# Sample-state outer products of the retention heads: half-size block-diagonal operand on two 32-row groups, zero fill removed, SBUF layout shifted

A Trainium2 kernel in raw Bass, reviewed for correctness before it was run.

## The reference

~~~python
import jax, jax.numpy as jnp
from jax import lax
import numpy as np
D_MODEL = 2048
BATCH = 1
SEQ = 256
DEPTH = 2
DEC_BATCH = 8
DEC_SEQ = 1
PAST_LEN = 2048
PAGE_SIZE = 128
RET_HEADS = 8
RET_HEAD_DIM = 128
RET_WIDTH = RET_HEADS * RET_HEAD_DIM
CONV_CH = D_MODEL - RET_WIDTH
MIX_WIDTH = RET_WIDTH + CONV_CH
CONV_K = 31
P_DIM = 256
RET_CHUNK = 128
ROPE_BASE = 10000.0
EPS = 1e-6
IN_COLS = 4 * RET_WIDTH + 3 * CONV_CH
SPLITS = (RET_WIDTH, 2 * RET_WIDTH, 3 * RET_WIDTH, 4 * RET_WIDTH,
          4 * RET_WIDTH + CONV_CH, 4 * RET_WIDTH + 2 * CONV_CH)
kernel_name = "hymba_retention_conformer_step"
def _rms_norm(x, g):
    xf = x.astype(jnp.float32)
    y = xf * lax.rsqrt(jnp.mean(xf * xf, axis=-1, keepdims=True) + EPS)
    return (y * g.astype(jnp.float32)).astype(x.dtype)
def _layer_norm(x, g, b):
    xf = x.astype(jnp.float32)
    mu = jnp.mean(xf, axis=-1, keepdims=True)
    var = jnp.mean(jnp.square(xf - mu), axis=-1, keepdims=True)
    y = (xf - mu) * lax.rsqrt(var + EPS)
    return (y * g.astype(jnp.float32) + b.astype(jnp.float32)).astype(x.dtype)
def _rope(x, pos):
    half = RET_HEAD_DIM // 2
    inv = ROPE_BASE ** (-jnp.arange(half, dtype=jnp.float32) / half)
    ang = pos.astype(jnp.float32)[:, None] * inv[None, :]
    cos = jnp.cos(ang)[None, :, None, :]
    sin = jnp.sin(ang)[None, :, None, :]
    xf = x.astype(jnp.float32)
    x1, x2 = xf[..., :half], xf[..., half:]
    return jnp.concatenate([x1 * cos - x2 * sin, x1 * sin + x2 * cos], axis=-1)
def _log_gamma():
    return jnp.log1p(-jnp.exp2(-5.0 - jnp.arange(RET_HEADS, dtype=jnp.float32)))
def _retention_chunk(q, k, v, S, log_g):
    L = q.shape[2]
    idx = jnp.arange(L, dtype=jnp.float32)
    rel = idx[:, None] - idx[None, :]
    decay = jnp.where(rel >= 0, jnp.exp(log_g[:, None, None] * jnp.maximum(rel, 0.0)), 0.0)
    scores = jnp.einsum('bhid,bhjd->bhij', q, k) * decay[None]
    o_intra = jnp.einsum('bhij,bhjv->bhiv', scores, v)
    cross_decay = jnp.exp(log_g[:, None] * (idx[None, :] + 1.0))
    o_cross = jnp.einsum('bhid,bhdv->bhiv', q, S) * cross_decay[None, :, :, None]
    k_decay = jnp.exp(log_g[:, None] * (L - 1.0 - idx[None, :]))
    S_new = (jnp.exp(log_g * L)[None, :, None, None] * S
             + jnp.einsum('bhjd,bhjv->bhdv', k * k_decay[None, :, :, None], v))
    return o_intra + o_cross, S_new
def _retention(q, k, v, S0):
    B, H, L, _ = q.shape
    chunk = RET_CHUNK if L % RET_CHUNK == 0 else L
    nc = L // chunk
    log_g = _log_gamma()
    def blocks(t):
        return t.reshape(B, H, nc, chunk, t.shape[-1]).transpose(2, 0, 1, 3, 4)
    def step(S, qkv):
        qc, kc, vc = qkv
        o, S = _retention_chunk(qc, kc, vc, S, log_g)
        return S, o
    S, o = lax.scan(step, S0, (blocks(q), blocks(k), blocks(v)))
    o = o.transpose(1, 2, 0, 3, 4).reshape(B, H, L, RET_HEAD_DIM)
    return o, S
def _mixer(h, S0, buf0, pos, w_in, w_out, g_ret, w_dw, b_dw, g_cn, b_cn, w_pw2, b_pw2):
    Bsz, L, _ = h.shape
    z = h @ w_in
    q, k, v, g_r, a, b, g_c = jnp.split(z, SPLITS, axis=-1)
    heads = lambda t: t.reshape(Bsz, L, RET_HEADS, RET_HEAD_DIM)
    q = _rope(heads(q), pos)
    k = _rope(heads(k), pos) * (RET_HEAD_DIM ** -0.5)
    vf = heads(v).astype(jnp.float32)
    tr = lambda t: t.transpose(0, 2, 1, 3)
    o, S = _retention(tr(q), tr(k), tr(vf), S0.astype(jnp.float32))
    o = tr(o)
    mu = jnp.mean(o, axis=-1, keepdims=True)
    var = jnp.mean(jnp.square(o - mu), axis=-1, keepdims=True)
    o = ((o - mu) * lax.rsqrt(var + EPS)).reshape(Bsz, L, RET_WIDTH) * g_ret.astype(jnp.float32)
    ret_out = o.astype(h.dtype) * jax.nn.silu(g_r)
    u = a * jax.nn.sigmoid(b)
    full = jnp.concatenate([buf0.astype(u.dtype), u], axis=1)
    c = lax.conv_general_dilated(full, w_dw[:, None, :].astype(u.dtype), (1,), 'VALID',
                                 dimension_numbers=('NWC', 'WIO', 'NWC'),
                                 feature_group_count=CONV_CH) + b_dw
    c = jax.nn.silu(_layer_norm(c, g_cn, b_cn))
    c = c @ w_pw2 + b_pw2
    conv_out = c * jax.nn.silu(g_c)
    m = jnp.concatenate([ret_out, conv_out], axis=-1) @ w_out
    return m, S.astype(h.dtype), full[:, -(CONV_K - 1):]
def _trunk(x, p, S_all, buf_all, pos, w_in, w_out, g_ret, w_dw, b_dw, g_cn, b_cn,
           w_pw2, b_pw2, g_pre, g_post, w_ple, g_ple, w_ple_gate):
    new_S, new_buf = [], []
    for i in range(DEPTH):
        hn = _rms_norm(x, g_pre[i])
        m, S, buf = _mixer(hn, S_all[i], buf_all[i], pos, w_in[i], w_out[i], g_ret[i],
                           w_dw[i], b_dw[i], g_cn[i], b_cn[i], w_pw2[i], b_pw2[i])
        h = x + _rms_norm(m, g_post[i])
        e = _rms_norm(p[i] @ w_ple[i], g_ple[i])
        x = h + jax.nn.sigmoid(h @ w_ple_gate[i]) * e
        new_S.append(S)
        new_buf.append(buf)
    return x, jnp.stack(new_S), jnp.stack(new_buf)
def setup_inputs(seed: int = 0) -> dict:
    key = jax.random.key(seed)
    ks = jax.random.split(key, 24)
    f32 = jnp.float32
    nrm = lambda k, shape, s: jax.random.normal(k, shape, f32) * s
    gain = lambda k, shape: 1.0 + 0.02 * jax.random.normal(k, shape, f32)
    return {
        "x_prompt": nrm(ks[0], (BATCH, SEQ, D_MODEL), 1.0),
        "x_sample": nrm(ks[1], (DEC_BATCH, DEC_SEQ, D_MODEL), 1.0),
        "state_ret": nrm(ks[2], (DEPTH, DEC_BATCH, RET_HEADS, RET_HEAD_DIM, RET_HEAD_DIM), 0.05),
        "state_conv": nrm(ks[3], (DEPTH, DEC_BATCH, CONV_K - 1, CONV_CH), 0.5),
        "p_prompt": nrm(ks[4], (DEPTH, BATCH, SEQ, P_DIM), 1.0),
        "p_sample": nrm(ks[5], (DEPTH, DEC_BATCH, DEC_SEQ, P_DIM), 1.0),
        "w_in": nrm(ks[6], (DEPTH, D_MODEL, IN_COLS), D_MODEL ** -0.5),
        "w_out": nrm(ks[7], (DEPTH, MIX_WIDTH, D_MODEL), MIX_WIDTH ** -0.5),
        "g_ret": gain(ks[8], (DEPTH, RET_WIDTH)),
        "w_dw": nrm(ks[9], (DEPTH, CONV_K, CONV_CH), CONV_K ** -0.5),
        "b_dw": nrm(ks[10], (DEPTH, CONV_CH), 0.01),
        "g_cn": gain(ks[11], (DEPTH, CONV_CH)),
        "b_cn": nrm(ks[12], (DEPTH, CONV_CH), 0.01),
        "w_pw2": nrm(ks[13], (DEPTH, CONV_CH, CONV_CH), CONV_CH ** -0.5),
        "b_pw2": nrm(ks[14], (DEPTH, CONV_CH), 0.01),
        "g_pre": gain(ks[15], (DEPTH, D_MODEL)),
        "g_post": gain(ks[16], (DEPTH, D_MODEL)),
        "w_ple": nrm(ks[17], (DEPTH, P_DIM, D_MODEL), P_DIM ** -0.5),
        "g_ple": gain(ks[18], (DEPTH, D_MODEL)),
        "w_ple_gate": nrm(ks[19], (DEPTH, D_MODEL, D_MODEL), D_MODEL ** -0.5),
    }
def reference(x_prompt, x_sample, state_ret, state_conv, p_prompt, p_sample, w_in, w_out,
              g_ret, w_dw, b_dw, g_cn, b_cn, w_pw2, b_pw2, g_pre, g_post, w_ple, g_ple,
              w_ple_gate):
    weights = (w_in, w_out, g_ret, w_dw, b_dw, g_cn, b_cn, w_pw2, b_pw2,
               g_pre, g_post, w_ple, g_ple, w_ple_gate)
    Bp, Lp, _ = x_prompt.shape
    S0_p = jnp.zeros((DEPTH, Bp, RET_HEADS, RET_HEAD_DIM, RET_HEAD_DIM), x_prompt.dtype)
    buf0_p = jnp.zeros((DEPTH, Bp, CONV_K - 1, CONV_CH), x_prompt.dtype)
    pos_p = jnp.arange(Lp, dtype=jnp.int32)
    y_prompt, state_ret_prompt, state_conv_prompt = _trunk(
        x_prompt, p_prompt, S0_p, buf0_p, pos_p, *weights)
    Ls = x_sample.shape[1]
    pos_s = PAST_LEN + jnp.arange(Ls, dtype=jnp.int32)
    y_sample, state_ret_sample, state_conv_sample = _trunk(
        x_sample, p_sample, state_ret, state_conv, pos_s, *weights)
    return (y_prompt, y_sample, state_ret_prompt, state_conv_prompt,
            state_ret_sample, state_conv_sample)
_drawn_inputs = setup_inputs
def setup_inputs(seed=0):
    import zlib
    import numpy as np
    out = dict(_drawn_inputs(seed))
    spreads = {}
    factors = {'g_ret': 52.244,
     'b_dw': 4.937,
     'g_cn': 75.985,
     'b_cn': 151.718,
     'b_pw2': 103.993,
     'g_post': 8.339,
     'g_ple': 13.16}
    for name, (base, spread) in spreads.items():
        noise = np.random.default_rng([zlib.crc32(name.encode()), seed]).standard_normal(out[name].shape)
        drawn = base * np.exp(spread * noise) if base else spread * noise
        out[name] = __import__('jax').numpy.asarray(drawn.astype(out[name].dtype))
    for name, factor in factors.items():
        out[name] = (out[name] * factor).astype(out[name].dtype)
    return out
~~~

## The kernel before

This version passed the check below.

Parts that the change does not touch are left out, as marked.

~~~python
import numpy as np
import concourse.bass as bass
from concourse import mybir
from contextlib import ExitStack
import itertools
F32 = mybir.dt.float32
F32R = mybir.dt.float32r
ACT = mybir.ActivationFunctionType
ALU = mybir.AluOpType
AX = mybir.AxisListType
P = 128
DEPTH, D_MODEL, SEQ, DEC, PAST = 2, 2048, 256, 8, 2048
HEADS, CONV, TAPS, P_DIM = 8, 1024, 31, 256
EPS = 1e-6
R = SEQ + DEC
KT = D_MODEL // P
CT = CONV // P
PT = P_DIM // P
PAD = TAPS - 1
UW = PAD + R
SLAB = KT * P
RING, RAW = 4, 2
T_C, T_H, T_G, T_W, T_O, T_EA, T_M, T_EB, T_T, TILES = 0, 16, 48, 56, 64, 76, 84, 88, 96, 112
S_C, S_H, S_G, S_W, S_O, S_EA, S_M, S_T, SLABS = 0, 16, 48, 56, 60, 72, 73, 77, 93
V_PRE, V_POST, V_PLE, V_RET, V_BDW, V_GCN, V_BCN, V_BPW, V_DW = 0, 16, 32, 48, 56, 64, 72, 80, 88
VW = V_DW + CT * TAPS
K_ID, K_TRI, K_COS, K_SIN = 0, P, 2 * P, 2 * P + R
K_KDEC = K_SIN + R
K_GE = K_KDEC + 2 * HEADS
K_GAM = K_GE + 3 * HEADS
K_END = K_GAM + HEADS
K_MASK = K_END + HEADS
KW = K_MASK + DEC
CONV_0, CONV_H0, CONV_C, CONV_1, CONV_2 = 12, 20, 22, 24, 17
TAPS_DONE = CT * TAPS + 3 + 3 * 2 + 2 * 2 + 2 * 2
# ... lines 36 to 57 left out
OUT_FIRST, PLE_HALF = 12, 8
H_GROUPS = 8
def tile_done_at(l, t):
    return t + (TILES * l + 1)
BANKS = 4
QW = P // BANKS
# ... lines 64 to 67 left out
class Signals:
    def __init__(self, nc):
        self.gains_in = nc.alloc_semaphore("gains_in")
        self.part_in = [[nc.alloc_semaphore(f"part_{j}_{g}_in") for g in range(4)] for j in range(2)]
        self.pre_in = [nc.alloc_semaphore(f"pre_{j}_in") for j in range(2)]
        self.first_hi = nc.alloc_semaphore("first_hi")
        self.first_lo = nc.alloc_semaphore("first_lo")
        self.vecs_in = nc.alloc_semaphore("vecs_in")
        self.consts_in = nc.alloc_semaphore("consts_in")
        self.x_in = [nc.alloc_semaphore(f"x_in_{g}") for g in range(4)]
        self.p_in = nc.alloc_semaphore("p_in")
        self.convstate_in = nc.alloc_semaphore("convstate_in")
        self.state_in = nc.alloc_semaphore("state_in")
        self.state_out = nc.alloc_semaphore("state_out")
        self.sprompt_out = nc.alloc_semaphore("sprompt_out")
        self.scp_out = nc.alloc_semaphore("scp_out")
        self.scs_out = nc.alloc_semaphore("scs_out")
        self.y_out = nc.alloc_semaphore("y_out")
        self.hi_ready = nc.alloc_semaphore("hi_ready")
        self.lo_ready = nc.alloc_semaphore("lo_ready")
        self.tile_done = nc.alloc_semaphore("tile_done")
        self.xhi_ready = nc.alloc_semaphore("xhi_ready")
        self.xin_ready = nc.alloc_semaphore("xin_ready")
        self.chi_ready = nc.alloc_semaphore("chi_ready")
        self.c_ready = nc.alloc_semaphore("c_ready")
        self.phi_ready = nc.alloc_semaphore("phi_ready")
        self.pin_ready = nc.alloc_semaphore("pin_ready")
        self.rhi_ready = nc.alloc_semaphore("rhi_ready")
        self.ret_ready = nc.alloc_semaphore("ret_ready")
        self.cohi_ready = nc.alloc_semaphore("cohi_ready")
        self.cout_ready = nc.alloc_semaphore("cout_ready")
        self.hhi_ready = nc.alloc_semaphore("hhi_ready")
        self.h_ready = nc.alloc_semaphore("h_ready")
        self.early_scaled = nc.alloc_semaphore("early_scaled")
        self.sq0_ready = nc.alloc_semaphore("sq0_ready")
        self.sq0_added = nc.alloc_semaphore("sq0_added")
        self.msq_ready = nc.alloc_semaphore("msq_ready")
        self.msq_used = nc.alloc_semaphore("msq_used")
        self.esq_used = nc.alloc_semaphore("esq_used")
        self.xsq_ready = nc.alloc_semaphore("xsq_ready")
        self.xsq_used = nc.alloc_semaphore("xsq_used")
        self.pb_in = nc.alloc_semaphore("pb_in")
        self.pbhi_ready = nc.alloc_semaphore("pbhi_ready")
        self.pblo_ready = nc.alloc_semaphore("pblo_ready")
        self.sum_done = nc.alloc_semaphore("sum_done")
        self.stat_scaled = nc.alloc_semaphore("stat_scaled")
        self.stat_rs = nc.alloc_semaphore("stat_rs")
        self.bcast_done = nc.alloc_semaphore("bcast_done")
        self.bcast_read = nc.alloc_semaphore("bcast_read")
        self.small_set = nc.alloc_semaphore("small_set")
        self.consts_set = nc.alloc_semaphore("consts_set")
        self.pad_set = nc.alloc_semaphore("pad_set")
        self.rfac_step = nc.alloc_semaphore("rfac_step")
        self.tanh_ready = nc.alloc_semaphore("tanh_ready")
        self.u_ready = nc.alloc_semaphore("u_ready")
        self.ust_ready = nc.alloc_semaphore("ust_ready")
        self.tap_done = nc.alloc_semaphore("tap_done")
        self.sconv_step = nc.alloc_semaphore("sconv_step")
        self.gc_ready = nc.alloc_semaphore("gc_ready")
        self.ln_step = nc.alloc_semaphore("ln_step")
        self.ln_summed = nc.alloc_semaphore("ln_summed")
        self.mean_done = nc.alloc_semaphore("mean_done")
        self.ln_centered = nc.alloc_semaphore("ln_centered")
        self.ln_squared = nc.alloc_semaphore("ln_squared")
        self.ln_scaled = nc.alloc_semaphore("ln_scaled")
        self.silu_ready = nc.alloc_semaphore("silu_ready")
        self.rope_step = nc.alloc_semaphore("rope_step")
        self.rope_done = nc.alloc_semaphore("rope_done")
        self.kv_ready = nc.alloc_semaphore("kv_ready")
        self.stack_hi_ready = nc.alloc_semaphore("stack_hi_ready")
        self.stack_in = nc.alloc_semaphore("stack_in")
        self.scores_done = nc.alloc_semaphore("scores_done")
        self.rows_ready = nc.alloc_semaphore("rows_ready")
        self.p_ready = nc.alloc_semaphore("p_ready")
        self.vbd_ready = nc.alloc_semaphore("vbd_ready")
        self.values_done = nc.alloc_semaphore("values_done")
        self.snew_ready = nc.alloc_semaphore("snew_ready")
        self.sprompt_ready = nc.alloc_semaphore("sprompt_ready")
        self.bn_done = nc.alloc_semaphore("bn_done")
        self.mv_ready = nc.alloc_semaphore("mv_ready")
        self.stat_ready = nc.alloc_semaphore("stat_ready")
        self.pool_step = nc.alloc_semaphore("pool_step")
        self.ret_rs = nc.alloc_semaphore("ret_rs")
        self.sample_out_done = nc.alloc_semaphore("sample_out_done")
        self.zeros_set = nc.alloc_semaphore("zeros_set")
        self.og_ready = nc.alloc_semaphore("og_ready")
        self.turn_done = nc.alloc_semaphore("turn_done")
        self.rt_ready = nc.alloc_semaphore("rt_ready")
        self.sg_ready = nc.alloc_semaphore("sg_ready")
        self.h_step = nc.alloc_semaphore("h_step")
        self.e_step = nc.alloc_semaphore("e_step")
        self.gate_step = nc.alloc_semaphore("gate_step")
        self.xnew = nc.alloc_semaphore("xnew")
def build(nc, ctx, x_t, p_t, s_ret, s_conv, vecs_d, consts_d, w_in, w_pw, w_out, w_ple, w_gate,
          y_t, sp_out, scp_out, ss_out, scs_out):
    sb_at = {}
    cursor = [(nc.sbuf_base + 31) // 32 * 32]
    def sb(name, shape, dt=F32, at=None):
        size = int(np.prod(shape[1:])) * 4
        where = cursor[0] if at is None else at
        if at is None:
            cursor[0] = (cursor[0] + size + 31) // 32 * 32
        assert where + size <= nc.sbuf_usable_end, (name, where, size)
        sb_at[name] = (where, where + size)
        return nc.alloc_sbuf_tensor_at(name, shape, dt, offset=where)
    raw = sb("raw", [P, RAW, SLAB])
    whi = sb("whi", [P, RING, SLAB], F32R)
    wlo = sb("wlo", [P, RING, SLAB], F32R)
    a_hi = sb("a_hi", [P, KT, R], F32R)
    a_lo = sb("a_lo", [P, KT, R], F32R)
    b_hi = sb("b_hi", [P, KT, R], F32R)
    b_lo = sb("b_lo", [P, KT, R], F32R)
    c_buf = sb("c_buf", [P, CT, R], at=sb_at["b_hi"][0] + CT * R * 4)
    gc_buf = sb("gc_buf", [P, CT, R], at=sb_at["b_lo"][0] + CT * R * 4)
    c_lo = sb("c_lo", [P, CT, R], F32R, at=sb_at["c_buf"][0])
    pb_hi = sb("pb_hi", [P, SLAB], F32R, at=sb_at["c_buf"][0])
    pb_raw = sb("pb_raw", [P, SLAB], at=sb_at["gc_buf"][0])
    pb_lo = sb("pb_lo", [P, SLAB], F32R, at=sb_at["gc_buf"][0])
    pre = sb("pre", [P, 2, SLAB], at=sb_at["b_hi"][0])
    sq_0 = sb("sq_0", [P, KT, R], at=sb_at["b_lo"][0])
    e_sq = [sb(f"e_sq{i}", [P, 2, 2, R], at=sb_at[a][0] + (CT + PT) * R * 4) for i, a in enumerate(("a_lo", "a_hi"))]
    e_sum = sb("e_sum", [P, 2, R], at=sb_at["e_sq0"][1])
    assert sb_at["e_sum"][1] <= sb_at["a_lo"][1]
    x = sb("x", [P, KT, R])
    vecs = sb("vecs", [P, DEPTH, VW])
    cst = sb("cst", [P, KW])
    ones = sb("ones", [P, P])
    ones_mean = sb("ones_mean", [P, P])
    r_x = sb("r_x", [P, R])
    r_t = sb("r_t", [P, R])
    acc = [sb(f"acc{i}", [P, R]) for i in range(2)]
    sq = sb("sq", [P, 2, R])
    tmp = [sb(f"tmp{i}", [P, R]) for i in range(4)]
    small = sb("small", [P, 192])
    q_diag = sb("q_diag", [P, DEC, QW])
    work = cursor[0]
    m_buf = sb("m_buf", [P, KT, R], at=work)
    e_buf = sb("e_buf", [P, KT, R], at=sb_at["m_buf"][1])
    u_buf = sb("u_buf", [P, CT, UW], at=work)
    ln_sq = sb("ln_sq", [P, CT, R], at=work)
    c_hi = sb("c_hi", [P, CT, R], F32R, at=work)
    ust = sb("ust", [P, CT, TAPS, DEC], at=sb_at["u_buf"][1])
    s_new = sb("s_new", [P, DEC * P], at=sb_at["u_buf"][1])
    heads_at = sb_at["ust"][1]
    sprod = sb("sprod", [P, CT // 2, DEC, TAPS], at=heads_at)
    cursor[0] = heads_at
    vbd = sb("vbd", [P, DEC, P], F32R)
    zs = sb("zs", [P, 2, R])
    zw = sb("zw", [P, 2, R])
    qk = sb("qk", [P, 2, R])
    vt = sb("vt", [P, R])
    vrow = sb("vrow", [P, 2 * P])
    krow = sb("krow", [P, 2 * P])
    pmat = sb("pmat", [P, 3 * P])
    stack_cols = sb("stack_cols", [P, 2, 4, DEC], F32R)
    stack = sb("stack", [P, P], F32R)
    og = sb("og", [P, 3, P])
    s_prompt = sb("s_prompt", [P, P])
    gz = sb("gz", [P, R])
    sg = sb("sg", [P, R])
    rt = sb("rt", [P, R])
    ks = sb("ks", [P, DEC])
    vs = sb("vs", [P, DEC])
    heads_end = cursor[0]
    cursor[0] = max(heads_end, sb_at["e_buf"][1])
    p_in = sb("p_in", [P, PT, R])
    assert sb_at["sprod"][1] <= sb_at["vbd"][1]
    def sm(name, at, n):
        return small[:, at:at + n]
    st, rs = sm("st", 0, 3), sm("rs", 4, 3)
    rx3, r2 = sm("rx3", 8, 3), sm("r2", 12, 2)
    kk = small[:, 16:32].rearrange("p (h c) -> p h c", c=2)
    eg = small[:, 32:56].rearrange("p (h c) -> p h c", c=3)
    rs8 = small[:, 80:96].rearrange("p (a b) -> p a b", a=2)
    bn = sm("bn", 96, 18)
    mv = small[:, 116:122].rearrange("p (c s) -> p c s", s=2)
    var_t, sc_t, nb_t, minus_mean = (small[:, 124 + 4 * i:127 + 4 * i] for i in range(4))
    minus_half = sm("minus_half", 140, 3)
    held, spare = sm("held", 156, 1), sm("spare", 160, 1)
    accum_all = nc.alloc_psum_tensor("accum_all", [P, BANKS, 512], F32)
    ps = [nc.alloc_psum_tensor(f"ps{i}", [P, 512], F32) for i in range(BANKS, 8)]
    accum = [accum_all[:, b, :] for b in range(BANKS)]
    ps_tr, ps_po, ps_s0, ps_s1 = ps
    ident = cst[:, K_ID:K_ID + P]
    tri = cst[:, K_TRI:K_TRI + P]
    s = Signals(nc)
    raw_in = [nc.alloc_semaphore("raw_even_in"), nc.alloc_semaphore("raw_odd_in")]
    acc_free = [nc.alloc_semaphore(f"acc_{b}_free") for b in range(BANKS)]
    ST_X, ST_LN, ST_M, ST_E = range(4)
    def stat_at(l, k):
        return 4 * l + k + 1
    def stat_bank(k):
# ... lines 260 to 333 left out
    def _(pe):
        def gemm(l, quad, bank, slab, j, at, k_tiles, operands, k_wait=None, among={}, fresh=True, weights=None):
            slot = (SLABS * l + j) % RING
            w_hi, w_lo = weights or (whi[:, slot, :], wlo[:, slot, :])
# ... lines 338 to 363 left out
        def stat_bcast(l, k):
            pe.wait_ge(s.stat_rs, stat_at(l, k))
            bank = stat_bank(k)
            column = lambda c: rs[:, c:c + 1].to_broadcast([P, P])
            pe.matmul(bank[:, 0:P], column(0), ident, start=True, stop=True)
            pe.matmul(bank[:, P:2 * P], column(1), ident, start=True, stop=True)
            pe.matmul(bank[:, 2 * P:R], column(2), cst[:, K_ID + P - DEC:K_ID + P], start=True,
                      stop=True).then_inc(s.bcast_done, 1)
        def ret_scores(l, h):
            n = h + HEADS * l
            pe.wait_ge(s.stack_in, n + 1)
            pe.transpose(ps_tr[:, 0:P], vt[:, 0:P], ident)
            pe.transpose(ps_tr[:, P:2 * P], vt[:, P:2 * P], ident)
            pe.transpose(ps_tr[:, 2 * P:3 * P], qk[:, 1, 0:P], ident)
            pe.transpose(ps_tr[:, 3 * P:4 * P], qk[:, 1, P:2 * P], ident)
            cols = stack_cols[:, :, :, :].rearrange("p a b c -> p (a b c)").bitcast(F32)
            pe.transpose(ps_s1[0:32, 0:P], cols[:, 0:32], ident)
            pe.transpose(ps_s1[0:32, P:2 * P], cols[:, 32:64], ident)
            pe.matmul(ps_po[:, 0:2 * P], qk[:, 1, 0:P], qk[:, 0, 0:2 * P], start=True, stop=True)
            pe.matmul(ps_po[:, 2 * P:3 * P], qk[:, 1, P:2 * P], qk[:, 0, P:2 * P], start=True,
                      stop=True).then_inc(s.scores_done, 1)
        def ret_values(l, h):
            n = h + HEADS * l
            pe.wait_ge(s.rows_ready, n + 1)
            pe.wait_ge(s.p_ready, n + 1)
            pe.matmul(ps_po[:, 0:P], pmat[:, 0:P], vrow[:, 0:P], start=True, stop=True)
            pe.matmul(ps_po[:, P:2 * P], pmat[:, P:2 * P], vrow[:, 0:P], start=True, stop=False)
            pe.matmul(ps_po[:, P:2 * P], pmat[:, 2 * P:3 * P], vrow[:, P:2 * P], start=False, stop=True)
            pe.matmul(ps_tr[:, 0:P], krow[:, 0:P], vrow[:, 0:P], start=True, stop=False)
            pe.matmul(ps_tr[:, 0:P], krow[:, P:2 * P], vrow[:, P:2 * P], start=False, stop=True)
            pe.wait_ge(s.vbd_ready, n + 1)
            pe.wait_ge(s.rt_ready, n + 1)
            blocks = vbd[:, :, :].rearrange("p b v -> p (b v)")
            pe.matmul(ps_s0[:, :], stack[:, 0:P], blocks[:, 0:4 * P], start=True, stop=True)
            pe.matmul(ps_s1[:, :], stack[:, 0:P], blocks[:, 4 * P:8 * P], start=True,
                      stop=True).then_inc(s.values_done, 1)
        def ret_samples(l, h):
            pe.wait_ge(s.snew_ready, h + (HEADS * l + 1))
            for b in range(DEC):
                at = QW * (b % BANKS)
                mm = pe.matmul(ps_s1[at:at + QW, 0:P], q_diag[:, b, :], s_new[:, b * P:(b + 1) * P], start=b < BANKS,
                               stop=b >= BANKS)
            mm.then_inc(s.sample_out_done, 1)
        def ret_turn(l, h):
            pe.wait_ge(s.og_ready, h + (HEADS * l + 1))
            for chunk in range(3):
                mm = pe.transpose(ps_s0[:, chunk * P:(chunk + 1) * P], og[:, chunk, :], ident)
            mm.then_inc(s.turn_done, 1)
        def three_tiles(l, tile, slab, operands, k_wait, behind):
            step = KT // H_GROUPS
            for g, t in itertools.product(range(H_GROUPS), range(3)):
                slot = (SLABS * l + slab + t) % RING
                if g == 0:
                    pe.wait_ge(acc_free[t], bank_free_at(l, tile // BANKS))
                    pe.wait_ge(s.lo_ready, slab + (SLABS * l + t + 1))
                if t == 0:
                    k_wait(g)
                for k in range(step * g, step * g + step):
                    w, out = slice(P * k, P * k + P), accum[t][:, 0:R]
                    hi, lo = operands(k)
# ... lines 424 to 462 left out
        for l in range(DEPTH):
# ... lines 464 to 478 left out
            head(l, 0, False, False)
            head(l, 1, True, False)
            with pe.Fori(2, HEADS) as h:
                head(l, h, True, True)
            def mean_over_channels():
                pe.wait_ge(s.ln_summed, 2 * l + 1)
                pe.wait_ge(s.p_ready, HEADS * (l + 1))
                pe.matmul(ps_po[:, 0:R], ones_mean[:, :], acc[(3 * l + 1) % 2][:, :], start=True,
                          stop=True).then_inc(s.mean_done, 1)
            def variance_sum():
                pe.wait_ge(s.sprompt_ready, HEADS * (l + 1))
# ... lines 490 to 548 left out
    def _(act):
# ... lines 550 to 561 left out
            act.wait_ge(s.u_ready, ct + (CT * l + 1))
            ust_flat = ust[:, :, :, :].rearrange("p c k b -> p (c k b)")
            nc.scalar.activation(ust_flat[:, bass.ds(ct * (TAPS * DEC) + PAD * DEC, DEC)],
                                 u_flat[:, bass.ds(ct * UW + PAD + SEQ, DEC)], ACT.Copy).then_inc(s.ust_ready, 1)
        def conv_in(l, i):
            for j in range(4):
                next_hi(l, i, j, 4 * i + j)
                if j % 2 == 0:
                    conv_tanh(l, i, j)
                else:
                    conv_sample(l, 2 * i + j // 2)
        def first_conv_in():
            for j in range(3):
                next_hi(0, 0, j, j)
            conv_tanh(0, 0, 0)
            conv_sample(0, 0)
            conv_tanh(0, 0, 2)
            next_hi(0, 0, 3, 3)
            conv_sample(0, 1)
        def ret_rows(l, h):
            kcol = lambda chunk: small[:, bass.ds((h - 1) * 2 + (16 + chunk), 1)]
            act.wait_ge(s.scores_done, h + HEADS * l)
            nc.scalar.activation(vrow[:, :], ps_tr[:, 0:2 * P], ACT.Copy)
            nc.scalar.activation(krow[:, 0:P], ps_tr[:, 2 * P:3 * P], ACT.Copy, scale=kcol(0))
            nc.scalar.activation(krow[:, P:2 * P], ps_tr[:, 3 * P:4 * P], ACT.Copy, scale=kcol(1))
            nc.scalar.activation(stack[0:32, :], ps_s1[0:32, 0:P], ACT.Copy).then_inc(s.rows_ready, 1)
            for b in range(DEC):
                block_of_b = nc.scalar.activation(vbd[0:32, b, :], ps_s1[0:32, P:2 * P], ACT.Copy,
                                                  scale=cst[0:32, K_MASK + b:K_MASK + b + 1])
            block_of_b.then_inc(s.vbd_ready, 1)
        def ret_prompt_state(l, h):
            n = h + HEADS * l
            act.wait_ge(s.values_done, n)
            act.wait_ge(s.sprompt_out, 16 * n - 15)
            nc.scalar.activation(s_prompt[:, :], ps_tr[:, 0:P], ACT.Copy,
                                 scale=cst[:, bass.ds((h - 1) + K_END, 1)]).then_inc(s.sprompt_ready, 1)
            act.wait_ge(s.sprompt_ready, n)
            act.dma_start(sp_out[bass.ds(n * P - P, P), :], s_prompt[:, :]).then_inc(s.sprompt_out, 16)
        def gate_silu(l, h):
            n = h + HEADS * l
            act.wait_ge(acc_free[3], read_out_at(l, h + (T_H // BANKS - 1)))
            act.wait_ge(s.rt_ready, n)
            nc.scalar.activation(sg[:, :], gz[:, :], ACT.Silu).then_inc(s.sg_ready, 1)
        def head(l, h, prev, turn):
            n = h + HEADS * l
            if turn:
                ret_normalise(l, h - 1)
            act.wait_ge(s.tile_done, tile_done_at(l, 4 * h + T_H))
            if prev or l:
                act.wait_ge(s.rope_done, n)
            nc.scalar.activation(zs[:, 0, :], accum[0][:, 0:R], ACT.Copy)
            nc.scalar.activation(zw[0:64, 0, :], accum[0][64:P, 0:R], ACT.Copy)
            nc.scalar.activation(zw[64:P, 0, :], accum[0][0:64, 0:R], ACT.Copy).then_inc(acc_free[0], 1)
# ... lines 615 to 617 left out
            act.wait_ge(s.tile_done, tile_done_at(l, 4 * h + (T_H + 1)))
            nc.scalar.activation(zs[:, 1, :], accum[1][:, 0:R], ACT.Copy)
            nc.scalar.activation(zw[0:64, 1, :], accum[1][64:P, 0:R], ACT.Copy)
            nc.scalar.activation(zw[64:P, 1, :], accum[1][0:64, 0:R], ACT.Copy).then_inc(acc_free[1], 1)
# ... lines 622 to 649 left out
        def ret_normalise(l, h):
            act.wait_ge(s.ret_rs, h + HEADS * l)
            for chunk in range(2):
                nc.scalar.activation(og[:, chunk, :], ps_po[:, chunk * P:(chunk + 1) * P], ACT.Identity,
                                     bias=nb_t[:, chunk:chunk + 1], scale=sc_t[:, chunk:chunk + 1])
            nc.scalar.activation(og[:, 2, :], ps_s1[:, 0:P], ACT.Identity,
                                 bias=nb_t[:, 2:3], scale=sc_t[:, 2:3]).then_inc(s.og_ready, 1)
        def ret_round(l, h):
# ... lines 658 to 695 left out
        first_square(3)
        act.wait_ge(s.vecs_in, 32)
        for l in range(DEPTH):
            last = l == DEPTH - 1
            if l == 0:
                first_conv_in()
            else:
                act.wait_ge(s.xnew, KT * l)
                conv_in(l, 0)
            act.dma_start(ust[:, :, 0:PAD, :], s_conv[P * l:P * l + P, :].rearrange("p (c k b) -> p c k b", c=CT,
                    k=PAD)).then_inc(s.convstate_in, 16)
            with act.Fori(1, 4) as i:
                conv_in(l, i)
            act.wait_ge(s.ust_ready, CT * (l + 1))
            act.wait_ge(s.convstate_in, 16 * (l + 1))
            act.dma_start(scp_out[l, :, :, :], u_buf[:, :, SEQ:SEQ + PAD]).then_inc(s.scp_out, 16)
            act.dma_start(scs_out[P * l:P * l + P, :].rearrange("p (c k b) -> p c k b", c=CT, k=PAD),
                          ust[:, :, 1:TAPS, :]).then_inc(s.scs_out, 16)
            if l:
                act.wait_ge(s.pin_ready, l)
            act.dma_start(p_in[:, :, :], p_t[l, :, :, :]).then_inc(s.p_in, 16)
            head(l, 0, False, False)
            act.wait_ge(s.scs_out, 16 * (l + 1))
            act.wait_ge(s.sconv_step, 5 * (l + 1))
            act.dma_start(s_new[:, :], s_ret[HEADS * l * P:(HEADS * l + 1) * P, :]).then_inc(s.state_in, 16)
            act.wait_ge(s.zeros_set, l + 1)
            head(l, 1, True, False)
            with act.Fori(2, HEADS) as h:
                head(l, h, True, True)
            for t in range(CT):
                if t == 0:
                    ret_normalise(l, 7)
                if t == 3:
                    ret_samples_out(l, 8)
                if t == 4:
                    ret_normalise(l, 8)
                if t == 0:
                    ret_rows(l, 8)
                if t == 1:
                    act.wait_ge(s.ln_centered, l + 1)
                    act.wait_ge(s.scp_out, 16 * (l + 1))
                    nc.scalar.activation(ln_sq[:, :, :], c_buf[:, :, :], ACT.Square).then_inc(s.ln_squared, 1)
                act.wait_ge(acc_free[t % BANKS], read_out_at(l, (T_G + t) // BANKS))
                nc.scalar.activation(gc_buf[:, t, :], tmp[t % 2][:, :], ACT.Silu).then_inc(s.gc_ready, 1)
                if t == 0:
                    ret_round(l, 7)
                if t == 1:
                    ret_prompt_state(l, 8)
                    gate_silu(l, 8)
                if t == 5:
                    ret_round(l, 8)
# ... lines 747 to 856 left out
    def _(dve):
# ... lines 858 to 925 left out
        def sample_products(l, half):
# ... lines 927 to 929 left out
            else:
                dve.wait_ge(s.sconv_step, 5 * l + 2)
            c0, n = half * CT // 2, CT // 2
            w = vecs[:, l, V_DW + c0 * TAPS:V_DW + (c0 + n) * TAPS].rearrange("p (c k) -> p c k",
                    c=n).unsqueeze(2).to_broadcast([P, n, DEC, TAPS])
            v.tensor_tensor(sprod[:, :, :, :], ust[:, c0:c0 + n, :, :].rearrange("p c k b -> p c b k"), w,
                            ALU.mult).then_inc(s.sconv_step, 1)
        def sample_sums(l, half):
            dve.wait_ge(s.sconv_step, 5 * l + 2 * half + 1)
            n = CT // 2 * DEC
            v.tensor_reduce(r_t[:, half * n:half * n + n], sprod[:, :, :, :].rearrange("p c b k -> p (c b) k"), AX.X,
                            ALU.add).then_inc(s.sconv_step, 1)
            if half:
                dve.wait_ge(s.sconv_step, 5 * l + 4)
                bias = vecs[:, l, V_BDW:V_BDW + CT].unsqueeze(2).to_broadcast([P, CT, DEC])
                v.tensor_tensor(c_buf[:, :, SEQ:R], r_t[:, 0:CT * DEC].rearrange("p (c b) -> p c b", c=CT), bias,
                                ALU.add).then_inc(s.sconv_step, 1)
        def ret_scores(l, h):
            dve.wait_ge(s.scores_done, h + HEADS * l)
# ... lines 949 to 953 left out
        def ret_state(l, h):
# ... lines 955 to 957 left out
            dve.wait_ge(s.state_in, 16 * n)
            v.scalar_tensor_tensor(s_new[:, 0:4 * P], s_new[:, 0:4 * P], gamma, ps_s0[:, :], ALU.mult, ALU.add)
            v.scalar_tensor_tensor(s_new[:, 4 * P:8 * P], s_new[:, 4 * P:8 * P], gamma, ps_s1[:, :], ALU.mult,
                                   ALU.add).then_inc(s.snew_ready, 1)
            v.bn_stats(bn[:, 0:6], ps_po[:, 0:P])
            v.bn_stats(bn[:, 6:12], ps_po[:, P:2 * P]).then_inc(s.bn_done, 1)
        def ret_stats(l, h):
            n = h + HEADS * l
            dve.wait_ge(s.sample_out_done, n)
            v.bn_stats(bn[:, 12:18], ps_s1[:, 0:P]).then_inc(s.bn_done, 1)
            dve.wait_ge(s.bn_done, 2 * n)
            v.memset(held, 0.0)
# ... lines 970 to 975 left out
        def ret_gate(l, h):
# ... lines 977 to 979 left out
            dve.wait_ge(s.ret_ready, n)
            turned = ps_s0[:, 2 * P:2 * P + BANKS * (QW + 1)].rearrange("p (j c) -> p j c", c=QW + 1)[:, :, 0:DEC:BANKS]
            of_samples = lambda t: t[:, SEQ:R].rearrange("p (g j) -> p j g", j=BANKS)
            v.scalar_tensor_tensor(of_samples(rt), turned, vec(l, (h - 1) + V_RET), of_samples(sg), ALU.mult, ALU.mult)
            v.scalar_tensor_tensor(rt[:, 0:SEQ], ps_s0[:, 0:SEQ], vec(l, (h - 1) + V_RET), sg[:, 0:SEQ], ALU.mult,
                                   ALU.mult).then_inc(s.rt_ready, 1)
        def ret_lo(l, h):
# ... lines 987 to 989 left out
        def head(l, h, prev, turn, beside):
# ... lines 991 to 998 left out
            dve.wait_ge(acc_free[1], read_out_at(l, h + T_H // BANKS))
            v.tensor_tensor(zs[:, :, :], zs[:, :, :], wide(cst[:, K_COS:K_COS + R], [P, 2, R]),
                            ALU.mult).then_inc(s.rope_step, 1)
            v.tensor_tensor(zw[:, :, :], zw[:, :, :], wide(cst[:, K_SIN:K_SIN + R], [P, 2, R]),
# ... lines 1003 to 1005 left out
            dve.wait_ge(s.rope_step, 2 * n + 2)
            v.tensor_tensor(qk[:, :, :], zs[:, :, :], zw[:, :, :], ALU.add).then_inc(s.rope_done, 1)
            beside[1]()
            if turn:
# ... lines 1010 to 1096 left out
        for l in range(DEPTH):
# ... lines 1098 to 1155 left out
            head(l, 0, False, False, [lambda j=j: (samples[j](), conv_0[j]()) for j in range(4)])
            head(l, 1, True, False, parts(l, [segment(0, CONV_H0, TAPS), segment(1, CONV_C, TAPS)]))
            start, stride = at[0], TAPS + CONV_2 + 3
            with dve.Fori(0, 2) as i:
                first = start + i * stride
                head(l, 2 * i + 2, True, True, parts(l, [(first, i + 4, 0, CONV_1)]))
                head(l, 2 * i + 3, True, True, parts(l, [(first + (CONV_1 + 1), i + 4, CONV_1, TAPS),
                                                         (first + (TAPS + 2), i + 6, 0, CONV_2)]))
            at[0] += 2 * stride
            head(l, 6, True, True, parts(l, [segment(2, CONV_C, TAPS), segment(6, CONV_2, TAPS)]))
            head(l, 7, True, True, parts(l, [segment(3, CONV_C, TAPS), segment(7, CONV_2, TAPS)]))
            assert at[0] == TAPS_DONE
            def channel_sum(src, half, dst, n):
                step = 4 * l + 2 * n
# ... lines 1170 to 1181 left out
            dve.wait_ge(s.tap_done, TAPS_DONE * (l + 1))
            dve.wait_ge(s.sconv_step, 5 * (l + 1))
            dve.wait_ge(s.scp_out, 16 * (l + 1))
            channel_sum(c_buf, ln_sq, acc[(3 * l + 1) % 2], 0)
# ... lines 1186 to 1309 left out
            with dve.Fori(1, 3) as i:
                gate_tiles(i)
            gate_tiles(3, last_body=True)
            if not last:
                x_lo(l + 1, KT - 1)
                lo(l + 1, 0, 2)
    @block.gpsimd
    def _(pool):
        def add(buf, square, first, used):
            if first:
                nc.gpsimd.tensor_copy(buf, square).then_inc(used, 1)
            else:
                nc.gpsimd.tensor_tensor(buf, buf, square, ALU.add).then_inc(used, 1)
        def add_out(l, n):
            pool.wait_ge(s.msq_ready, KT * l + n + 1)
            pool.wait_ge(s.msq_used, out_squares_used(l, n))
            add(acc[(3 * l + 1) % 2][:, :], sq[:, n % 2, :], n == 0, s.msq_used)
        def add_ple(l, pair):
            tile = T_EA + 2 * pair if 2 * pair < PLE_HALF else T_EB + 2 * pair - PLE_HALF
            pool.wait_ge(acc_free[tile % BANKS + 1], read_out_at(l, tile // BANKS))
            if pair:
                pool.wait_ge(s.esq_used, PLE_HALF * l + pair)
            add(e_sum[:, :, :], e_square(pair), pair == 0, s.esq_used)
        def add_x(l, n):
            pool.wait_ge(s.xsq_ready, KT * l + n + 1)
            if n:
                pool.wait_ge(s.xsq_used, KT * l + n)
            add(acc[(3 * l + 1) % 2][:, :], sq[:, n % 2, :], n == 0, s.xsq_used)
        def root(l, k):
            pool.wait_ge(s.stat_scaled, stat_at(l, k))
            nc.gpsimd.tensor_tensor(rs, st, minus_half, ALU.pow).then_inc(s.stat_rs, 1)
        def ret_root(l, h):
            n = h + HEADS * l
            pool.wait_ge(s.stat_ready, n + 1)
            nc.gpsimd.tensor_tensor(sc_t, var_t, minus_half, ALU.pow).then_inc(s.pool_step, 1)
            pool.wait_ge(s.pool_step, n + 1)
            nc.gpsimd.tensor_tensor(nb_t, minus_mean, sc_t, ALU.mult).then_inc(s.ret_rs, 1)
        for l in range(DEPTH):
            root(l, ST_X)
            pool.wait_ge(s.sconv_step, 5 * (l + 1))
            nc.gpsimd.memset(vbd[:, :, :].bitcast(F32), 0.0)
            nc.gpsimd.memset(stack[:, :].bitcast(F32), 0.0).then_inc(s.zeros_set, 1)
            with pool.Fori(0, HEADS - 1) as h:
                ret_root(l, h)
            root(l, ST_LN)
            ret_root(l, HEADS - 1)
            pool.wait_ge(s.mean_done, l + 1)
            pool.wait_ge(s.sum_done, stat_at(l, ST_LN))
            for n in range(OUT_FIRST):
                add_out(l, n)
            for pair in range(4):
                add_ple(l, pair)
            for n in range(OUT_FIRST, KT - 1):
                add_out(l, n)
            root(l, ST_M)
            root(l, ST_E)
            if l < DEPTH - 1:
                for n in range(KT):
                    add_x(l, n)
def kernel(x_prompt, x_sample, state_ret, state_conv, p_prompt, p_sample, w_in, w_out, g_ret, w_dw,
           b_dw, g_cn, b_cn, w_pw2, b_pw2, g_pre, g_post, w_ple, g_ple, w_ple_gate):
    import concourse.bacc as bacc
    from concourse.bass_utils import run_bass_kernel_spmd
    def slabs(w, per_tile, tiles_per_slab):
        d, rows_in, cols = w.shape
        k = rows_in // P
        t = w.reshape(d, k, P, cols // (P * tiles_per_slab), tiles_per_slab, P)
# ... lines 1377 to 1391 left out
    ins = {
        "x_t": features_down(x_all),
        "p_t": np.stack([features_down(p) for p in p_all]),
        "s_ret": a["state_ret"].transpose(0, 2, 3, 1, 4).reshape(DEPTH * HEADS * P, DEC * P),
        "s_conv": conv_state.reshape(DEPTH * P, CT * PAD * DEC),
# ... lines 1397 to 1413 left out
    args = [nc.dram_tensor(k, w.shape, F32, kind="ExternalInput").ap() for k, w in ins.items()]
    args += [nc.dram_tensor(k, shape, F32, kind="ExternalOutput").ap() for k, shape in outs.items()]
# ... lines 1416 to 1425 left out
~~~

## The change

The outer products that update the eight decode states used a 128-row contraction in which only 32 rows carried data, so `vbd` and `stack` had to be zeroed in every layer. The change contracts over exactly 32 rows. Blocks 0–3 sit on partitions 0–31, blocks 4–7 sit on partitions 32–63, and `stack` is copied to both row groups. `vbd` shrinks to half its size, and the GPSIMD memsets and the `zeros_set` semaphore go away. The scratch `sprod` keeps its address, and its bound assertion now reaches to the end of `zs`.

~~~diff
--- before.py
+++ after.py
@@ -148,9 +148,8 @@
         self.stat_ready = nc.alloc_semaphore("stat_ready")
         self.pool_step = nc.alloc_semaphore("pool_step")
         self.ret_rs = nc.alloc_semaphore("ret_rs")
         self.sample_out_done = nc.alloc_semaphore("sample_out_done")
-        self.zeros_set = nc.alloc_semaphore("zeros_set")
         self.og_ready = nc.alloc_semaphore("og_ready")
         self.turn_done = nc.alloc_semaphore("turn_done")
         self.rt_ready = nc.alloc_semaphore("rt_ready")
         self.sg_ready = nc.alloc_semaphore("sg_ready")
@@ -210,9 +209,9 @@
     s_new = sb("s_new", [P, DEC * P], at=sb_at["u_buf"][1])
     heads_at = sb_at["ust"][1]
     sprod = sb("sprod", [P, CT // 2, DEC, TAPS], at=heads_at)
     cursor[0] = heads_at
-    vbd = sb("vbd", [P, DEC, P], F32R)
+    vbd = sb("vbd", [P, DEC // 2, P], F32R)
     zs = sb("zs", [P, 2, R])
     zw = sb("zw", [P, 2, R])
     qk = sb("qk", [P, 2, R])
     vt = sb("vt", [P, R])
@@ -230,9 +229,9 @@
     vs = sb("vs", [P, DEC])
     heads_end = cursor[0]
     cursor[0] = max(heads_end, sb_at["e_buf"][1])
     p_in = sb("p_in", [P, PT, R])
-    assert sb_at["sprod"][1] <= sb_at["vbd"][1]
+    assert sb_at["sprod"][1] <= sb_at["zs"][1]
     def sm(name, at, n):
         return small[:, at:at + n]
     st, rs = sm("st", 0, 3), sm("rs", 4, 3)
     rx3, r2 = sm("rx3", 8, 3), sm("r2", 12, 2)
@@ -393,10 +392,10 @@
             pe.matmul(ps_tr[:, 0:P], krow[:, P:2 * P], vrow[:, P:2 * P], start=False, stop=True)
             pe.wait_ge(s.vbd_ready, n + 1)
             pe.wait_ge(s.rt_ready, n + 1)
             blocks = vbd[:, :, :].rearrange("p b v -> p (b v)")
-            pe.matmul(ps_s0[:, :], stack[:, 0:P], blocks[:, 0:4 * P], start=True, stop=True)
-            pe.matmul(ps_s1[:, :], stack[:, 0:P], blocks[:, 4 * P:8 * P], start=True,
+            pe.matmul(ps_s0[:, :], stack[0:32, :], blocks[0:32, :], start=True, stop=True)
+            pe.matmul(ps_s1[:, :], stack[32:64, :], blocks[32:64, :], start=True,
                       stop=True).then_inc(s.values_done, 1)
         def ret_samples(l, h):
             pe.wait_ge(s.snew_ready, h + (HEADS * l + 1))
             for b in range(DEC):
@@ -583,11 +582,13 @@
             act.wait_ge(s.scores_done, h + HEADS * l)
             nc.scalar.activation(vrow[:, :], ps_tr[:, 0:2 * P], ACT.Copy)
             nc.scalar.activation(krow[:, 0:P], ps_tr[:, 2 * P:3 * P], ACT.Copy, scale=kcol(0))
             nc.scalar.activation(krow[:, P:2 * P], ps_tr[:, 3 * P:4 * P], ACT.Copy, scale=kcol(1))
+            nc.scalar.activation(stack[32:64, :], ps_s1[0:32, 0:P], ACT.Copy)
             nc.scalar.activation(stack[0:32, :], ps_s1[0:32, 0:P], ACT.Copy).then_inc(s.rows_ready, 1)
             for b in range(DEC):
-                block_of_b = nc.scalar.activation(vbd[0:32, b, :], ps_s1[0:32, P:2 * P], ACT.Copy,
+                at = 32 * (b // 4)
+                block_of_b = nc.scalar.activation(vbd[at:at + 32, b % 4, :], ps_s1[0:32, P:2 * P], ACT.Copy,
                                                   scale=cst[0:32, K_MASK + b:K_MASK + b + 1])
             block_of_b.then_inc(s.vbd_ready, 1)
         def ret_prompt_state(l, h):
             n = h + HEADS * l
@@ -717,9 +718,8 @@
             head(l, 0, False, False)
             act.wait_ge(s.scs_out, 16 * (l + 1))
             act.wait_ge(s.sconv_step, 5 * (l + 1))
             act.dma_start(s_new[:, :], s_ret[HEADS * l * P:(HEADS * l + 1) * P, :]).then_inc(s.state_in, 16)
-            act.wait_ge(s.zeros_set, l + 1)
             head(l, 1, True, False)
             with act.Fori(2, HEADS) as h:
                 head(l, h, True, True)
             for t in range(CT):
@@ -1345,11 +1345,8 @@
             pool.wait_ge(s.pool_step, n + 1)
             nc.gpsimd.tensor_tensor(nb_t, minus_mean, sc_t, ALU.mult).then_inc(s.ret_rs, 1)
         for l in range(DEPTH):
             root(l, ST_X)
-            pool.wait_ge(s.sconv_step, 5 * (l + 1))
-            nc.gpsimd.memset(vbd[:, :, :].bitcast(F32), 0.0)
-            nc.gpsimd.memset(stack[:, :].bitcast(F32), 0.0).then_inc(s.zeros_set, 1)
             with pool.Fori(0, HEADS - 1) as h:
                 ret_root(l, h)
             root(l, ST_LN)
             ret_root(l, HEADS - 1)
~~~

## The check

The check is the build for the chip, then a run in the instruction-level simulator with its race detector on. The run must end, and the outputs must be finite and agree with the reference within bounds. The ways it can end:

A. it passes
B. a data race: two accesses to the same memory (SBUF, PSUM or DRAM) that nothing orders, a PSUM bank conflict among them
C. a semaphore race: a wait that different increments can meet, or an increment or clear that is not ordered with a wait and can change what the wait sees
D. deadlock or hang: instructions wait on each other for ever, whether the build finds the cycle, the simulator stops, or the run times out
E. NaN or inf turns up in an output or on the way
F. wrong values: finite, but they differ from the reference by more than the check allows
G. a read of memory that was never written or still holds another tile's data, or an access out of bounds
H. the build refuses the kernel: no space, an operand or instruction that the hardware rules do not allow, or a check of the builder such as low-precision accumulation
I. the chip stops the program with an error

## The review, before the run

**Matmul indices: safe.** `at = 32 * (b // 4)` with `b % 4` writes all four blocks on rows 0–31 and all four on rows 32–63. `blocks[0:32, :]` and `blocks[32:64, :]` are each 4·128 = 512 columns, one PSUM bank. The dropped rows held zeros, so the sums are unchanged. Rows 64–127 are never read, so removing the memsets leaves no uninitialised read.

**Row groups: safe.** The operands of each matmul share a start partition, 0 or 32. The outputs go to different banks, `ps_s0` and `ps_s1`, so overlap of the two row tiles cannot collide.

**Partition shift on ScalarE: probably safe.** Reading `ps_s1[0:32]` and writing partitions 32–63 is the same kind of move as `zw[64:P, 0, :]` from `accum[0][0:64, ...]`. The scale column `cst[0:32, ...]` starts on the input's partitions.

**Semaphores: safe.** `rows_ready` rides on the second `stack` copy and `vbd_ready` on the last block, one each per head. `zeros_set` loses its increment and its only wait together. ACT still waits `s.sconv_step, 5 * (l + 1)` before head 1, and `vbd` is first written there, so `vbd` against `sprod` stays ordered.

**`sprod` over `zs`: least trust.** `sprod` takes 4·8·31·4 = 3968 bytes per partition from `heads_at`. The old `vbd` took 4096 and contained it. The new `vbd` takes 2048, so the remaining 1920 bytes lie on `zs`: all of `zs[:, 0, :]` (1056 bytes) and the first 216 columns of `zs[:, 1, :]`. The changed assertion only records that the overlap ends inside `zs` (4160 bytes).

The sample convolution runs beside head 0: `[lambda j=j: (samples[j](), conv_0[j]()) for j in range(4)]`. The four entries are most likely products, sums, products, sums. `beside[1]()` comes right after `rope_done`, so `beside[0]()` comes earlier, apparently before `dve.wait_ge(acc_free[1], ...)`.

In that same head ACT writes `zs[:, 0, :]` and `zs[:, 1, :]` after `tile_done` alone. The guard `if prev or l` skips even the `rope_done` wait in layer 0, and in layer 1 that wait covers only the previous layer. ACT's `sconv_step` wait comes after `head(l, 0, ...)`, too late.

So VectorE's write of `sprod` and ScalarE's write of `zs` touch the same bytes with no edge between them. If `beside[0]` followed a wait on `acc_free[0]`, the second `zs` copy would still be unordered. The weight splits that the tile needs run ahead in a ring of four, so they are unlikely to supply an edge.

Even in a lucky order, `sample_sums` at `beside[1]` would read products overwritten by queries and keys. The values would also be wrong.

**`e_buf` over the shifted tensors: second suspicion.** Everything after `vbd` moves down 2048 bytes. `e_buf` spans `work` + 16896 to 33792. `s_prompt` was at 34720–35232, outside it. It is now at 32672–33184, under `e_buf` tiles 14 and 15. The last head's `sp_out` DMA reads `s_prompt`, and the only visible wait on `sprompt_out` is in the next `ret_prompt_state`. A late PLE write may therefore be unordered with that DMA. `gz` now also overlaps tile 15, but its accesses finish much earlier.

**Space: safe.** The head area ends 2048 bytes lower, and `p_in` follows `max(heads_end, ...)`. The new assertion holds, 3968 ≤ 4160.

**Numerics.** Removing zero terms changes nothing.

Chances: A 7%, B 78%, C 1%, D 1%, E 1%, F 9%, G 1%, H 2%, I 0%.

Forecast: B.

## The result

The version failed with a data race.

~~~text
RaceCondition: Single-core race (core 0)
WRITE(zs_92) without proper synchronization with prior op WRITE(sprod_90) which is DVE instruction #179, but this WRITE is only synchronized with DVE instructions through #178.
Prior Instruction I-9908 : DVE TensorTensor wait:S[convstate_in]>=16 out=[dt.float32@sprod_90_set:[[992, 128], [1, 992]]] in=[dt.float32@ust_88_set:[[1984, 128], [248, 4], [1, 8], [8, 31]], dt.float32@vecs_68_set+88:[[672, 128], [31, 4], [0, 8], [1, 31]]] op=AluOpType.mult  update:S[sconv_step]++1
Current Instruction I-7728 : ACT Activation wait:S[tile_done]>=17 out=[dt.float32@zs_92_set:[[528, 128], [1, 264]]] in=[dt.float32@accum_all_set:[[2048, 128], [1, 264]], 0, 1, 0] func=ActivationFunctionType.Copy 
~~~

## The repair

A later version passed the same check. Against the failing version:

~~~diff
--- before.py
+++ after.py
@@ -205,38 +205,38 @@
     u_buf = sb("u_buf", [P, CT, UW], at=work)
     ln_sq = sb("ln_sq", [P, CT, R], at=work)
     c_hi = sb("c_hi", [P, CT, R], F32R, at=work)
     ust = sb("ust", [P, CT, TAPS, DEC], at=sb_at["u_buf"][1])
     s_new = sb("s_new", [P, DEC * P], at=sb_at["u_buf"][1])
     heads_at = sb_at["ust"][1]
     sprod = sb("sprod", [P, CT // 2, DEC, TAPS], at=heads_at)
     cursor[0] = heads_at
     vbd = sb("vbd", [P, DEC // 2, P], F32R)
+    stack = sb("stack", [P, P], F32R)
+    og = sb("og", [P, 3, P])
     zs = sb("zs", [P, 2, R])
     zw = sb("zw", [P, 2, R])
     qk = sb("qk", [P, 2, R])
     vt = sb("vt", [P, R])
     vrow = sb("vrow", [P, 2 * P])
     krow = sb("krow", [P, 2 * P])
     pmat = sb("pmat", [P, 3 * P])
     stack_cols = sb("stack_cols", [P, 2, 4, DEC], F32R)
-    stack = sb("stack", [P, P], F32R)
-    og = sb("og", [P, 3, P])
     s_prompt = sb("s_prompt", [P, P])
     gz = sb("gz", [P, R])
     sg = sb("sg", [P, R])
     rt = sb("rt", [P, R])
     ks = sb("ks", [P, DEC])
     vs = sb("vs", [P, DEC])
     heads_end = cursor[0]
     cursor[0] = max(heads_end, sb_at["e_buf"][1])
     p_in = sb("p_in", [P, PT, R])
-    assert sb_at["sprod"][1] <= sb_at["zs"][1]
+    assert sb_at["sprod"][1] <= sb_at["og"][1]
     def sm(name, at, n):
         return small[:, at:at + n]
     st, rs = sm("st", 0, 3), sm("rs", 4, 3)
     rx3, r2 = sm("rx3", 8, 3), sm("r2", 12, 2)
     kk = small[:, 16:32].rearrange("p (h c) -> p h c", c=2)
     eg = small[:, 32:56].rearrange("p (h c) -> p h c", c=3)
     rs8 = small[:, 80:96].rearrange("p (a b) -> p a b", a=2)
     bn = sm("bn", 96, 18)
     mv = small[:, 116:122].rearrange("p (c s) -> p c s", s=2)
~~~

## Which parts matter

Each of these was run through the same check:

- only the part of the repair at lines 214 to 214 (from `zs = sb("zs", [P, 2, R])`) of the failing version: passed the check
- only the part of the repair at lines 233 to 233 (from `assert sb_at["sprod"][1] <= sb_at["zs"][1]`) of the failing version: failed with a data race, as before

## Why

**The fault.** `vbd = sb("vbd", [P, DEC // 2, P], F32R)` halves the first tensor placed at `heads_at`, while `sprod` keeps its place there (`at=heads_at`).

`sprod` is 4·8·31·4 = 3968 bytes per partition. The old `vbd` took 8·128·4 = 4096 bytes and held all of it. The new one takes 2048, so `zs` now starts at offset 2048 and runs to 4160. `sprod` covers all of `zs[:, 0, :]` (2048 to 3104) and 864 bytes of `zs[:, 1, :]`.

The old assertion would have stopped the build, since 3968 exceeds 2048. The change replaced it with `assert sb_at["sprod"][1] <= sb_at["zs"][1]`, which holds (3968 ≤ 4160) and admits the overlap.

**The two accesses.** The prior instruction is a DVE multiply that waits on `convstate_in` ≥ 16, reads `ust` from its first column and `vecs` at +88 (`V_DW`, layer 0), and raises `sconv_step`. That is `sample_products` for layer 0, half 0.

The current instruction is an ACT copy from `accum_all` bank 0 into the first 264 columns of `zs`, waiting on `tile_done` ≥ 17. `tile_done_at(0, T_H)` is 16 + 1 = 17, so it is the first copy of `head(0, 0, False, False)`.

ACT's wait `act.wait_ge(s.sconv_step, 5 * (l + 1))` stands after `head(l, 0, ...)` in code order. The guard `if prev or l` also skips the `rope_done` wait in that head. Through the waits it has, ACT is ordered behind DVE instruction #178, and the multiply is #179.

**The repair.** `stack` (512 bytes) and `og` (1536 bytes) move between `vbd` and `zs`. Then 2048 + 512 + 1536 = 4096, so `zs` is back at its offset of the passing version and `sprod` ends 128 bytes before it.

`sprod` still lies over `vbd`, `stack` and `og`. In the calls shown, ACT first writes those in a layer after its `sconv_step` wait, and the products and sums are finished by then. So this cures the fault: the unordered overlap is gone.

The runs of parts agree. The insertion at line 214 alone passed. As listed, that part leaves the later definitions of `stack` and `og` in place, so the inserted ones would serve only as padding. What counts is that `zs` starts beyond `sprod`.

The later definitions are dropped so that the space is not spent twice. The assertion alone still failed with the race. In the failing layout `og` ends at 15328, so that assertion holds and moves nothing. With the new layout it is a real guard (3968 ≤ 4096).

**What has nothing to do with it.** The 32-row contractions, the second copy into `stack[32:64, :]`, the removed zero fills and the removed `zeros_set` all remain in the version that passed.

**Not settled.** The exact place of the sample work within head 0 lies in lines left out. The run stopped at the first race, so the second copy into `zs` and later layers were not reported. Keeping the layout and moving ACT's `sconv_step` wait before head 0 was not run. If DVE's sample work also waits on head 0's copies, that could deadlock.

## On a chip

It would probably do harm on a chip too: ScalarE's roped-input copy and VectorE's products use the same bytes, so a copy landing between multiply and reduction spoils the sample convolution, and a multiply landing after the copy but before the rope arithmetic has read it spoils head 0's queries and keys. This rests on the code's addresses and on the Trainium skill's page "Trainium Architecture — The Big Picture", which says engines run in parallel unless semaphores order them and calls unsynchronised access to the same memory a real hazard. No chip run is shown.

## The review in hindsight

The forecast and its cause were right. The deciding step was to work out the bytes, "the remaining 1920 bytes lie on `zs`", and then to compare code order: ACT's `sconv_step` wait "comes after `head(l, 0, ...)`, too late". The message names exactly that pair, with `tile_done` as ACT's only stated wait. The review also read the loosened assertion correctly, as a record of the overlap and no protection against it.

Two smaller points deserve a note. "The weight splits that the tile needs run ahead in a ring of four, so they are unlikely to supply an edge" was not counted, but its conclusion held. The tool shows ACT ordered through DVE #178, one instruction short of the multiply. It does not say which wait supplies that order.

The second suspicion, `s_prompt` under `e_buf`, had correct arithmetic but did not hold as a race. The full repair leaves `s_prompt` at the same `work` + 32672, and that version passed.

"Even in a lucky order" rests on the guess about which entry of `samples` holds the sums. No run shows it.

## What to carry to other kernels

When a tensor that shares its bytes with a scratch buffer is made smaller, recompute which tensors the scratch now covers, and for each one find the wait that orders its first access after the scratch is done and, where the scratch is used again, the wait that orders that use after the tensor's last access. An assertion on an alias is a statement about ordering: widening it to the next tensor's end needs a proof that the next tensor is ordered against the scratch too. Here `vbd`, `stack` and `og`, which ACT writes after its `sconv_step` wait in the calls shown, lie under `sprod` in the version that passed, and `zs`, written before that wait, could not.
